# A change to a kernel

A Trainium2 kernel in raw Bass for eight cores. Each change is traced through the code before it is run; then its result is given, and at the end why.

## The inputs

From the reference program:

~~~python
D_MODEL = 1024
BATCH = 8
SEQ = 2048
DEPTH = 1
DEC_BATCH = 128
DEC_SEQ = 8
PAST_LEN = 16384
MIX_W = D_MODEL
LRU_W = MIX_W // 2
LRU_HEADS = 8
LRU_HD = LRU_W // LRU_HEADS
LRU_C = 8.0
CONV_W = 4
POOL_W = MIX_W - LRU_W
POOL_WINDOWS = (2, 4, 8, 16)
POOL_GROUPS = len(POOL_WINDOWS)
POOL_GW = POOL_W // POOL_GROUPS
POOL_BUF = max(POOL_WINDOWS) - 1
D_FF = ((8 * D_MODEL // 3 + 127) // 128) * 128
FFN_CONV_W = 3
EPS = 1e-6
def setup_inputs(seed: int = 0) -> dict:
    key = jax.random.key(seed)
    ks = iter(jax.random.split(key, 40))
    f32 = jnp.float32
    def nrm(shape, s):
        return jax.random.normal(next(ks), shape, f32) * s
    L = DEPTH
    a0 = jax.random.uniform(next(ks), (L, LRU_W), f32, 0.9, 0.999)
    s = a0 ** (1.0 / LRU_C)
    lam = jnp.log(s) - jnp.log1p(-s)
    return {
        "x_prompt": nrm((BATCH, SEQ, D_MODEL), 1.0),
        "x_sample": nrm((DEC_BATCH, DEC_SEQ, D_MODEL), 1.0),
        "c_prompt": nrm((BATCH, D_MODEL), 1.0),
        "c_sample": nrm((DEC_BATCH, D_MODEL), 1.0),
        "state_conv": nrm((L, DEC_BATCH, CONV_W - 1, LRU_W), 1.0),
        "state_lru": nrm((L, DEC_BATCH, LRU_W), 0.5),
        "state_pool": nrm((L, DEC_BATCH, POOL_BUF, POOL_W), 1.0),
        "state_ffn_conv": nrm((L, DEC_BATCH, FFN_CONV_W - 1, 2 * D_FF), 1.0),
        "w_ada": nrm((L, D_MODEL, 6 * D_MODEL), D_MODEL ** -0.5),
        "b_ada": nrm((L, 6 * D_MODEL), 0.01),
        "g_pre1": 1.0 + nrm((L, D_MODEL), 0.1),
        "w_in": nrm((L, D_MODEL, 2 * LRU_W + POOL_W), D_MODEL ** -0.5),
        "w_conv": nrm((L, CONV_W, LRU_W), CONV_W ** -0.5),
        "b_conv": nrm((L, LRU_W), 0.01),
        "w_a": nrm((L, LRU_HEADS, LRU_HD, LRU_HD), LRU_HD ** -0.5),
        "b_a": nrm((L, LRU_W), 0.01),
        "w_i": nrm((L, LRU_HEADS, LRU_HD, LRU_HD), LRU_HD ** -0.5),
        "b_i": nrm((L, LRU_W), 0.01),
        "lam": lam,
        "w_pool": nrm((L, POOL_GROUPS, POOL_GW, POOL_GW), POOL_GW ** -0.5),
        "pool_scale": 1.0 + nrm((L, POOL_W), 0.1),
        "w_out": nrm((L, LRU_W + POOL_W, D_MODEL), (LRU_W + POOL_W) ** -0.5),
        "g_post1": 1.0 + nrm((L, D_MODEL), 0.1),
        "g_pre2": 1.0 + nrm((L, D_MODEL), 0.1),
        "w_up": nrm((L, D_MODEL, 2 * D_FF), D_MODEL ** -0.5),
        "w_fconv": nrm((L, FFN_CONV_W, 2 * D_FF), FFN_CONV_W ** -0.5),
        "b_fconv": nrm((L, 2 * D_FF), 0.01),
        "w_down": nrm((L, D_FF, D_MODEL), D_FF ** -0.5),
        "g_post2": 1.0 + nrm((L, D_MODEL), 0.1),
    }
~~~

## The kernel

This version passes the check below. Parts that the changes do not touch are left out, as marked.

~~~python
import numpy as np
from contextlib import ExitStack
import concourse.bass as bass
import concourse.mybir as mybir
from concourse.bass_utils import run_bass_kernel_spmd
F32 = mybir.dt.float32
BF16 = mybir.dt.bfloat16
AF = mybir.ActivationFunctionType
ALU = mybir.AluOpType
NCORES = 8
D = 1024
SEQ = 2048
DFF = 2816
NJ = 22
TM = 512
NPT = SEQ // TM
NT = NPT + 1
# ... lines 18 to 21 left out
HS = 2 + SEQ
HB = HS + 160
HC = HB + 17
# ... lines 25 to 28 left out
V_CONV, V_GATE, V_PSC, V_FFN, V_BADA, V_INVC, NV = 0, 24, 40, 44, 220, 236, 296
SC, SL, SP_, PC, PL, PP, NSM = 0, 192, 256, 1216, 1228, 1232, 1292
# ... lines 31 to 43 left out
        self.sem = sem
        self.n = 0
    def inc(self, ins):
        ins.then_inc(self.sem, 1)
        self.n += 1
        return self.n
def nsub(k):
    return 1 if k == NPT else 4
def has(k, i=0):
    return 0 <= k < NT and i < nsub(k)
def turns(k):
    both = [(1, k + 1, 0), (1, k + 1, 1), (2, k - 1, 0), (2, k - 1, 1), (1, k + 1, 2), (1, k + 1, 3), (2, k - 1, 2), (2, k - 1, 3)]
    return [(n, t, i) for n, t, i in both if has(t, i)]
TURN = {key: n + 1 for n, key in enumerate(key for k in range(-1, NT + 1) for key in turns(k))}
def build_nc():
# ... lines 59 to 85 left out
    with ExitStack() as st:
        def at(name, off, shape, dt=F32):
            return nc.alloc_sbuf_tensor_at("sb_" + name, list(shape), dt, offset=BASE + off)
        def sem(name):
            return st.enter_context(nc.semaphore(name))
        vecs = at("vecs", 0, [128, NV])
        dvec = at("dvec", 1184, [128, 32])
# ... lines 93 to 96 left out
        stM = at("stM", 2080, [128, NSM])
# ... lines 98 to 100 left out
        w_out_sb = at("w_out_sb", 68160, [128, 8, 1024], BF16)
        wg_sb = at("wg_sb", 84544, [128, 8, 128], BF16)
        wpool_sb = at("wpool_sb", 86592, [128, 4, 128], BF16)
        SC1 = at("SC1", 87616, [128, 1024])
# ... lines 105 to 112 stand in the diff
        junk = at("junk", 137600, [128, 1024], BF16)
        hT = at("hT", 140864, [128, 8, TM], BF16)
        thr = at("thr", 149056, [128, 4, TM])
        thi = at("thi", 157248, [128, 4, TM])
# ... lines 117 to 124 stand in the diff
        stage = at("stage", 7936, [128, 2, 8, 1024], BF16)
        bada = at("bada", 40960, [12, 512])
        silu = at("silu", 2080, [128, 8, 17], BF16)
# ... lines 128 to 145 left out
        ps = st.enter_context(nc.psum_tensor("ps", [128, 8, 512], F32))
        d_vecs, d_cst, d_bada, d_sel, d_stm, d_stf = [sem("d_" + n) for n in ("vecs", "cst", "bada", "sel", "stm", "stf")]
        d_gb = [sem("d_gb%d" % i) for i in range(2)]
        d_ada = [sem("d_ada%d" % i) for i in range(2)]
        d_win = [sem("d_win%d" % i) for i in range(2)]
        d_wg, d_wpool, d_wout = sem("d_wg"), sem("d_wpool"), sem("d_wout")
        d_xn = [sem("d_xn%d" % i) for i in range(2)]
        d_x0 = [sem("d_x0%d" % i) for i in range(2)]
        d_xr = [sem("d_xr%d" % i) for i in range(2)]
        d_x1 = [sem("d_x1%d" % i) for i in range(2)]
        d_ms = [sem("d_ms%d" % i) for i in range(2)]
        d_mS1, d_mG, d_mS2 = sem("d_mS1"), sem("d_mG"), sem("d_mS2")
        d_wu = [sem("d_wu%d" % i) for i in range(4)]
        d_wdA, d_wdB, d_G2, d_so = sem("d_wdA"), sem("d_wdB"), sem("d_G2"), sem("d_so")
        d_xl = [sem("d_xl%d" % i) for i in range(4)]
        d_y = [sem("d_y%d" % i) for i in range(4)]
        d_ylast = sem("d_ylast")
        p_ada, p_bin, p_be, p_bc, p_T, p_P, p_X, p_B, p_Gt, p_Z, p_W, p_U, p_D = [
# ... lines 164 to 173 stand in the diff
            o = V_FFN + (h * NJ + j) * 4 + k
            return vecs[:, o:o + 1]
        def hb_gate(gate, q):
            return dvec[:, gate * 4 + q: gate * 4 + q + 1]
        def hcl(q):
            return dvec[:, 12 + q: 13 + q]
# ... lines 180 to 182 left out
        vg3 = vecs[:, V_GATE:V_GATE + 16].rearrange("p (q k) -> p q k", k=4)
        dv4 = dvec[:, 0:16].rearrange("p (k q) -> p k q", q=4)
        def seqs(k):
            return (128, 16, 8) if k == NPT else (TM, 1, TM)
        def v3(ap2d, k):
            return ap2d.rearrange("p (s w) -> p s w", s=seqs(k)[1])
# ... lines 189 to 197 stand in the diff
            return xs if k == NPT else xp[k * TM + i * 128: k * TM + (i + 1) * 128, :]
        def bank2(lo):
            return ps[:, lo:lo + 2, :].rearrange("p a b -> p (a b)")
        def x_rows(k, i):
            if k == 0 and i >= 2:
                return x0b[:, i - 2, :], d_x0[i - 2], 16
            return xn[:, i % 2, :], d_xn[i % 2], 16 * (2 * k + i // 2 if k else 1)
# ... lines 205 to 211 stand in the diff
        def ada_bank(pi):
            return {1: 7, 2: 4, 3: 6}.get(pi, 0)
        def wide_bank(pi):
            return {2: 2, 3: 6}.get(pi, 0)
        def last_turn(k):
            return max(TURN[key] for kk in range(-1, k + 1) for key in turns(kk))
        def u_ji(n):
            j, r = divmod(n, NT)
# ... lines 220 to 243 left out
        def pe_prog(pe):
            need = Need(pe)
            def ada(pi):
# ... lines 247 to 266 left out
                for half in range(2):
                    pe.matmul(ps[0:17, lo + half, :], lhsT=sel[:, 2 * PARTS[pi] + half, :], rhs=bada[:, :], start=True, stop=False)
                    for k in range(8):
                        ins = pe.matmul(ps[0:17, lo + half, :], lhsT=silu[:, k, :], rhs=stage[:, pi % 2, k, half * 512:(half + 1) * 512],
                                        start=False, stop=(k == 7))
                ins.then_inc(p_ada, 1)
            def shift_in(b):
# ... lines 274 to 277 left out
                for c in ((0, 1, 2, 3, 4, 5, 6, 7), (8, 9, 10, 11))[b]:
                    for k in range(8):
                        ins = pe.matmul(ps[:, (6, 0)[b], (c % 8) * 17:(c % 8 + 1) * 17], lhsT=w_in_sb[:, c, k, :], rhs=shT[:, k, :], start=(k == 0), stop=(k == 7))
                ins.then_inc(p_bin, 1)
            def bcast(pi):
                lo = wide_bank(pi)
                need(v_oh, 1)
                need(v_ada, pi + 1)
                for half in range(2):
                    ins = pe.matmul(ps[:, lo + half, :], lhsT=onerow[:, :], rhs=rt[0:17, ROWS[pi] % 2, half * 512:(half + 1) * 512], start=True, stop=True)
                ins.then_inc(p_bc, 1)
            def P(k, g):
                N = seqs(k)[0]
                need(d_win[1], 16)
                need(a_gg, 4 * k + 3 + g // 2)
                for kk in range(8):
                    ins = pe.matmul(ps[:, 2 + g, 0:N], lhsT=w_in_sb[:, 8 + g, kk, :], rhs=hT[:, kk, 0:N], start=(kk == 0), stop=(kk == 7))
                ins.then_inc(p_P, 1)
            def Q(k, q):
                N = seqs(k)[0]
                need(d_win[0], 16)
                if q < 2:
# ... lines 300 to 306 stand in the diff
                for half, sg in ((0, p_X), (1, p_B)):
                    for kk in range(8):
                        ins = pe.matmul(ps[:, 2 + 2 * (q % 2) + half, 0:N], lhsT=w_in_sb[:, 4 * half + q, kk, :], rhs=hT[:, kk, 0:N],
                                        start=(kk == 0), stop=(kk == 7))
                    ins.then_inc(sg, 1)
            def gates(k, q):
                N = seqs(k)[0]
                need(d_wg, 16)
                pe.wait_ge(g_xcb, 4 * k + q + 1)
                need(v_bin, 1)
                need(a_th, 4 * k + q)
# ... lines 318 to 336 stand in the diff
                need(a_Z, 4 * k + 4)
                need(v_mix, 4 * k + 4)
# ... lines 339 to 351 stand in the diff
                kind, k, i = key
                n = TURN[key]
                need(a_id, 1)
                if kind == 1:
                    pe.wait_ge(v_n1, sub(k, i) + 1)
                else:
                    pe.wait_ge(v_n2, sub(k, i) + 1)
                need(a_T, n - 2)
                if k == 1 and kind == 1:
                    need(v_bin, 2)
                if k == 0 and kind == 1:
                    need(a_bc, 1)
                elif key == (2, NPT, 0):
                    need(v_c, 2)
                else:
                    it = k - 1 if kind == 1 else k + 1
                    if it >= 1:
                        need(v_rw, sub(it - 1, 0) + 1)
                tb = turn_bank(n)
                slot = 2 * (kind - 1) + i % 2
                for c in range(8):
                    ins = pe.transpose(out=tb[:, c * 128:(c + 1) * 128], in_=hb[:, slot, c * 128:(c + 1) * 128], identity=identb[:])
                ins.then_inc(p_T, 1)
# ... lines 375 to 381 stand in the diff
                        ins = pe.matmul(ps[:, 4 + h, 0:17], lhsT=wu[:, 0, kk, h, :], rhs=h2T[:, kk, HB:HC], start=(kk == 0), stop=(kk == 7))
                ins.then_inc(p_be, 1)
            def U(n):
                j, i = u_ji(n)
                c0, N = u_cols(i)
                need(d_wu[j % 4], 16 * (j // 4 + 1))
                need(g_ms, 1)
                need(a_T, TURN[2, i, 3] if i < NPT else len(TURN))
# ... lines 390 to 396 stand in the diff
                if n == 3:
                    need(v_rw, NS)
                for h in range(2):
                    need(v_c, 2 * (n - 4) + h + 1)
                    if is_mixed(n - 4):
                        need(v_hs, u_ji(n - 4)[0] + 1)
                    for kk in range(8):
                        ins = pe.matmul(ps[:, 2 * (n % 4) + h, 0:N], lhsT=wu[:, j % 4, kk, h, :], rhs=h2T[:, kk, c0:c0 + N], start=(kk == 0), stop=(kk == 7))
                    ins.then_inc(p_U, 1)
            def Dn(i):
# ... lines 407 to 412 left out
                if i == NS - 1:
                    for half in range(2):
                        for j in range(NJ):
                            wd = wdA[:, j, :] if j < NWA else wdB[:, j - NWA, :]
                            ins = pe.matmul(ps[:, r + half, :], lhsT=fT[:, j, i * 128:(i + 1) * 128], rhs=wd[:, half * 512:(half + 1) * 512],
# ... lines 418 to 420 left out
                for j in range(NJ):
# ... lines 422 to 424 left out
                    for half in range(2):
                        ins = pe.matmul(ps[:, r + half, :], lhsT=fT[:, j, i * 128:(i + 1) * 128], rhs=wd[:, half * 512:(half + 1) * 512],
# ... lines 427 to 432 left out
            for k in range(NT + 1):
                if k < NT:
# ... lines 435 to 449 left out
                    P(k, 2)
                    P(k, 3)
                    if k == 0:
# ... lines 453 to 470 stand in the diff
                    bcast(3)
                    ada(4)
            shift_up()
            for n in range(4):
                U(n)
            T((2, NPT, 0))
# ... lines 477 to 480 left out
        def act_prog(act):
            need = Need(act)
            ch = Step(a_ch)
# ... lines 484 to 488 left out
            def norm1(k, i0):
                if not has(k, i0):
                    return
                n = min(2, nsub(k) - i0)
                for i in range(i0, i0 + n):
                    rows, done, cnt = x_rows(k, i)
                    need(a_ch, ch.n)
                    act.wait_ge(done, cnt)
                    c = ch.inc(act.activation(out=junk[:], in_=rows, func=AF.Square, accum_out=stat(S_N1, sub(k, i))))
                rstd(S_N1, sub(k, i0), n, c, a_r1)
            def sqW(k, i):
                if not has(k, i):
                    return
                s = sub(k, i)
                act.wait_ge(p_W, s + 1)
                need(a_ch, ch.n)
                c = ch.inc(act.activation(out=junk[:], in_=bank2(w_bank(k, i)), func=AF.Square, accum_out=stat(S_W, s)))
                rstd(S_W, s, 1, c, a_rW)
            def norm2(k, i):
                if not has(k, i):
                    return
                s = sub(k, i)
                act.wait_ge(v_x1, s + 1)
                need(a_ch, ch.n)
                c = ch.inc(act.activation(out=junk[:], in_=xr[:, i % 2, :], func=AF.Square, accum_out=stat(S_N2, s)))
                rstd(S_N2, s, 1, c, a_r2)
            def evT(key):
# ... lines 516 to 520 left out
                src = turn_bank(n).rearrange("p (c t) -> p c t", c=8)
                if kind == 1:
                    need(p_P, 4 * k)
                    act.copy(out=hT[:, :, i * 128:(i + 1) * 128], in_=src).then_inc(a_T, 1)
                elif k < NPT:
                    need(p_ada, 6)
                    c0 = 2 + k * TM + i * 128
                    act.copy(out=h2T[:, :, c0:c0 + 128], in_=src).then_inc(a_T, 1)
                else:
                    need(g_ms, 1)
                    dst = h2T[:, :, HS:HB].rearrange("p c (s w) -> p c s w", w=10)
                    for c in range(8):
                        ins = act.copy(out=dst[:, c, :, 2:10], in_=src[:, c, :].rearrange("p (s w) -> p s w", w=8))
                    ins.then_inc(a_T, 1)
            def spread(pi, dst):
                act.wait_ge(p_bc, WIDE[pi] + 1)
                act.copy(out=dst[:], in_=bank2(wide_bank(pi))).then_inc(a_bc, 1)
# ... lines 538 to 552 stand in the diff
                need(v_xc, 4 * k + q - 1)
                need(g_tc, 4 * k + q - 1)
                b = 2 + 2 * (q % 2)
                if k < NPT:
                    need(v_bin, 1)
                    act.activation(out=extc[:, q % 2, 3:3 + TM], in_=ps[:, b, :], func=AF.Identity, bias=bF[:, q, 0:1])
                else:
                    act.wait_ge(v_sb, 2 * q + 1)
# ... lines 561 to 563 left out
                act.activation(out=xc[:, q, 0:N], in_=ps[:, b, 0:N], func=AF.Identity, scale=v_conv(q, 3),
                               bias=dvec[:, 24 + q:25 + q] if k < NPT else v_conv(q, 4)).then_inc(a_xc, 1)
                act.wait_ge(p_B, 4 * k + q + 1)
                if k == NPT:
                    act.wait_ge(v_sb, 2 * q + 2)
                act.activation(out=gg[:, q, 0:N], in_=ps[:, b + 1, 0:N], func=AF.Gelu_apprx_tanh,
                               bias=bF[:, 4 + q, 0:1] if k < NPT else 0.0).then_inc(a_gg, 1)
            def tanh(k, q):
                N = seqs(k)[0]
# ... lines 573 to 576 left out
                act.activation(out=thi[:, q, 0:N], in_=ps[:, 7, 0:N], func=AF.Tanh, scale=0.5, bias=hb_gate(1, q)).then_inc(a_th, 1)
            def decay(k, q):
                if not has(k):
                    return
                N = seqs(k)[0]
                act.wait_ge(a_th, 4 * k + q + 1)
                act.activation(out=thr[:, q, 0:N], in_=thr[:, q, 0:N], func=AF.Exp, scale=hcl(q), bias=hcl(q)).then_inc(a_a, 1)
            def mult(k, p):
                if not has(k):
                    return
                N = seqs(k)[0]
                act.wait_ge(g_a2, 4 * k + 2 * p + 2)
                m = mbuf[:, 2 * p:2 * p + 2, 0:N]
                c = ch.inc(act.activation(out=m, in_=m, func=AF.Ln, scale=-1.0, bias=1.0))
                act.wait_ge(a_ch, c)
                act.activation(out=m, in_=m, func=AF.Exp, scale=0.5, bias=LOGHALF).then_inc(a_em, 1)
# ... lines 593 to 600 stand in the diff
                act.activation(out=silu[:], in_=cT, func=AF.Silu).then_inc(a_silu, 1)
                act.copy(out=identb[:], in_=cst[:, C_ID:C_ID + 128]).then_inc(a_id, 1)
            def setup2():
                act.wait_ge(d_vecs, 16)
                c = ch.inc(act.activation(out=dvec[:, 16:20], in_=vg3[:, :, 2], func=AF.Exp, scale=-1.0))
                act.wait_ge(a_ch, c)
                act.activation(out=dvec[:, 20:24], in_=dvec[:, 16:20], func=AF.Ln, scale=1.0, bias=1.0).then_inc(a_dv, 1)
            def shifted_bias(j):
# ... lines 609 to 617 left out
                for h in range(2):
                    src = ps[:, r + h, o:o + 1]
                    act.activation(out=beff[:, j % 2, h:h + 1], in_=src, func=AF.Identity, scale=wsum[:, h, j:j + 1], bias=v_ffn(h, j, 3)).then_inc(a_be, 1)
            def conv0(n):
# ... lines 622 to 624 left out
                for h in range(2):
# ... lines 626 to 628 left out
                    if i == NPT:
                        need(v_hw, j + 1)
                        bias = v_ffn(h, j, 3)
# ... lines 632 to 673 left out
            for k in range(NT):
# ... lines 675 to 680 left out
                tanh(k, 2)
                evP(k, 0)
                evP(k, 1)
# ... lines 684 to 709 stand in the diff
                evT((1, k + 1, 3))
                evT((2, k - 1, 2))
                evT((2, k - 1, 3))
# ... lines 713 to 733 left out
            act.wait_ge(v_F, NS + 1)
            act.dma_start(out=ys[:, 512:1024], in_=x1l[:, (NS - 1) % 4, 512:1024]).then_inc(d_ylast, 16)
            act.wait_ge(d_ylast, 16)
        def dve_prog(v):
            need = Need(v)
            ch = Step(v_ch)
            def setup():
# ... lines 741 to 752 stand in the diff
                v.tensor_scalar(out=dv4[:, 3, :], in0=dvec[:, 20:24], scalar1=-4.0, scalar2=None, op0=ALU.mult).then_inc(v_dv, 1)
            def ev_ada(pi):
                v.wait_ge(p_ada, pi + 1)
                lo = ada_bank(pi)
                if pi in ROWS:
                    src = ps[0:17, lo:lo + 2, :].rearrange("p a b -> p (a b)")
# ... lines 759 to 764 left out
                    if pi in (0, 3):
                        v.scalar_tensor_tensor(out=out, in0=src, scalar=1.0, in1=xr[0:17, r % 2, :], op0=ALU.add, op1=ALU.mult).then_inc(v_ada, 1)
# ... lines 767 to 770 left out
                src = ps[:, lo, 0:136].rearrange("p (c s) -> p c s", c=8)
                o = V_BADA + (0 if pi == 1 else 8)
                bias = vecs[:, o:o + 8].unsqueeze(2).to_broadcast([128, 8, 17])
                v.tensor_tensor(out=shT[:] if pi == 1 else sh2T[:], in0=src, in1=bias, op=ALU.add).then_inc(v_ada, 1)
            def ev_bin(b):
# ... lines 776 to 783 left out
                v.wait_ge(v_ch, c)
                v.tensor_tensor(out=dvec[:, 24:28], in0=dvec[:, 24:28], in1=taps[:, :, 4], op=ALU.add).then_inc(v_bin, 1)
            def seq_bias(c, bank, done, cnt):
                v.wait_ge(done, cnt)
                p3 = v3(ps[:, bank, 0:128], NPT)
                v.tensor_tensor(out=p3, in0=p3, in1=bF[:, c, 1:17].unsqueeze(2).to_broadcast([128, 16, 8]), op=ALU.add).then_inc(v_sb, 1)
            def n1(k, i):
                if not has(k, i):
# ... lines 792 to 795 left out
                else:
                    need(a_bc, 1)
# ... lines 798 to 833 stand in the diff
                x3 = v3(xc[:, q, 0:N], k)
                v.wait_ge(a_xc, 4 * k + q + 1)
                v.wait_ge(g_hc, 4 * k + q + 1)
                c = ch.inc(v.scalar_tensor_tensor(out=x3, in0=ev[:, :, 0:TS], scalar=v_conv(q, 0), in1=x3, op0=ALU.mult, op1=ALU.add))
                v.wait_ge(v_ch, c)
                c = ch.inc(v.scalar_tensor_tensor(out=x3, in0=ev[:, :, 1:1 + TS], scalar=v_conv(q, 1), in1=x3, op0=ALU.mult, op1=ALU.add))
                v.wait_ge(v_ch, c)
                v.scalar_tensor_tensor(out=x3, in0=ev[:, :, 2:2 + TS], scalar=v_conv(q, 2), in1=x3, op0=ALU.mult, op1=ALU.add).then_inc(v_xc, 1)
            def btA(k, q):
                if not has(k):
                    return
                N = seqs(k)[0]
                v.wait_ge(a_th, 4 * k + q + 1)
                need(v_xc, 4 * k + q + 1)
                ch.inc(v.scalar_tensor_tensor(out=thi[:, q, 0:N], in0=thi[:, q, 0:N], scalar=1.0, in1=xc[:, q, 0:N], op0=ALU.add, op1=ALU.mult))
            def btB(k, q):
                if not has(k):
                    return
                N, Sq, TS = seqs(k)
# ... lines 853 to 862 left out
                v.wait_ge(v_ch, c)
                ch.inc(v.tensor_tensor(out=b3[:, :, 0], in0=b3[:, :, 0], in1=tmp, op=ALU.add))
                v.memset(a3[:, :, 0], 0.0).then_inc(v_bt, 1)
            def scan(k, q):
                if not has(k):
                    return
                N = seqs(k)[0]
                v.wait_ge(v_bt, 4 * k + q + 1)
                need(g_hs, 4 * (k - 1) + q + 1)
                init = stM[:, PL + q:PL + q + 1] if k < NPT else 0.0
                v.tensor_tensor_scan(out=xc[:, q, 0:N], data0=thr[:, q, 0:N], data1=thi[:, q, 0:N], initial=init, op0=ALU.mult, op1=ALU.add).then_inc(v_hr, 1)
            def mix(k, q):
                if not has(k):
                    return
                N = seqs(k)[0]
# ... lines 878 to 884 stand in the diff
                s = sub(k, i)
                v.wait_ge(a_rW, s + 1)
                need(*((d_mG, 16) if k == NPT else (a_bc, 2)))
                if s >= 2:
                    need(v_x1, s - 1)
                else:
                    need(d_ms[i % 2], 32)
                    need(p_bc, 3)
                v.scalar_tensor_tensor(out=rt[:, i % 2, :], in0=bank2(w_bank(k, i)), scalar=stat(S_W, s), in1=G1s if k == NPT else G1[:], op0=ALU.mult, op1=ALU.mult).then_inc(v_rw, 1)
                v.wait_ge(v_rw, s + 1)
                v.wait_ge(d_xr[i % 2], 16 * (2 * k + i // 2 + 1))
                v.tensor_tensor(out=xr[:, i % 2, :], in0=rt[:, i % 2, :], in1=xr[:, i % 2, :], op=ALU.add).then_inc(v_x1, 1)
            def n2(k, i):
                if not has(k, i):
                    return
                s = sub(k, i)
                v.wait_ge(a_r2, s + 1)
                need(v_x1, s + 1)
                need(*((d_mS2, 16) if k == NPT else (a_bc, 3)))
                if s >= 2:
                    need(p_T, TURN[(2, k, i - 2) if i >= 2 else (2, k - 1, i + 2)])
                v.scalar_tensor_tensor(out=hb[:, 2 + i % 2, :], in0=xr[:, i % 2, :], scalar=stat(S_N2, s), in1=SC2s[:] if k == NPT else SC2[:], op0=ALU.mult, op1=ALU.mult).then_inc(v_n2, 1)
# ... lines 907 to 959 left out
            v.memset(stM[:, PC:NSM], 0.0).then_inc(v_init, 1)
            setup2()
            for k in range(NT):
# ... lines 963 to 967 left out
                    if k == 0 and q == 2:
                        ev_bin(1)
# ... lines 970 to 996 stand in the diff
                if k == 0:
                    ev_ada(2)
                n1(k + 1, 2)
                n1(k + 1, 3)
                n2(k - 1, 2)
                n2(k - 1, 3)
# ... lines 1003 to 1013 left out
        def pool_prog(g):
            need = Need(g)
# ... lines 1016 to 1041 stand in the diff
                if k < NPT:
                    need(g_tc, 4 * (k - 1) + q + 1)
                    src = stM[:, PC + q * 3: PC + q * 3 + 3].rearrange("p (s r) -> p s r", s=1)
                else:
                    need(d_stm, 16)
                    src = stM[:, SC + q * 48: SC + (q + 1) * 48].rearrange("p (s r) -> p s r", r=3)
                g.tensor_copy(out=conv3(k, q)[:, :, 0:3], in_=src).then_inc(g_hc, 1)
            def tail_c(k, q):
                TS = seqs(k)[2]
                g.wait_ge(a_xc, 4 * k + q + 1)
                g.wait_ge(g_hc, 4 * k + q + 1)
                if k < NPT:
                    dst = stM[:, PC + q * 3: PC + q * 3 + 3].rearrange("p (s r) -> p s r", s=1)
                else:
                    dst = stM[:, SC + q * 48: SC + (q + 1) * 48].rearrange("p (s r) -> p s r", r=3)
                g.tensor_copy(out=dst, in_=conv3(k, q)[:, :, TS:TS + 3]).then_inc(g_tc, 1)
            def xcast(k, q):
                N = seqs(k)[0]
# ... lines 1060 to 1062 left out
            def decay2(k, q):
                if not has(k):
                    return
                N = seqs(k)[0]
# ... lines 1067 to 1098 left out
            g.dma_start(out=wpool_sb[:].rearrange("p k n -> p (k n)"), in_=wpool_d).then_inc(d_wpool, 16)
            ada(2)
            ada(3)
            g.dma_start(out=w_out_sb[:].rearrange("p k n -> p (k n)"), in_=w_out).then_inc(d_wout, 16)
            for k in range(NT):
                if k == 2:
                    g.wait_ge(p_ada, 6)
                    g.wait_ge(v_ada, 5)
                    g.memset(h2T[:, :, HS:HB], 0.0)
                    for r in range(2):
                        g.tensor_scalar(out=h2T[:, :, r], in0=sh2T[:, :, 0], scalar1=-1.0, scalar2=None, op0=ALU.mult)
# ... lines 1110 to 1117 stand in the diff
                tail_c(k, 1)
                halo_c(k, 2)
                halo_c(k, 3)
                xcast(k, 2)
# ... lines 1122 to 1133 stand in the diff
                    decay2(k, q)
                if k == 0:
                    ada(5)
# ... lines 1137 to 1153 left out
        def sp_prog(sp):
# ... lines 1155 to 1225 left out
                load_xn(k + 2, 1)
            sp.wait_ge(v_bt, 4 * NT)
            sp.wait_ge(p_Gt, 4 * NT)
# ... lines 1229 to 1235 stand in the diff
            sample_rows(G2[:, 1, :], 3, d_G2)
            def load_x1(i):
                if i >= 4:
                    sp.wait_ge(d_y[i % 4], 16 * (i // 4))
# ... lines 1240 to 1242 left out
                sp.dma_start(out=x1l[:, i % 4, :], in_=x1scr[i]).then_inc(d_xl[i % 4], 16)
            for i in range(4):
                load_x1(i)
            sp.wait_ge(v_hs, NJ)
            sp.dma_start(out=st_out[:, NSM:NST], in_=stF[:].rearrange("p h j s r -> p (h j s r)")).then_inc(d_so, 16)
            for i in range(NS):
                sp.wait_ge(v_F, i + 1)
# ... lines 1250 to 1273 left out
    vecs = np.zeros((128, NV), f32)
# ... lines 1275 to 1365 left out
~~~

## The check

Each version is built for the chip and then run in the instruction-level simulator with its race detector on. The run must end, and the outputs must be finite and agree with the reference within bounds. A version can fail by a data race, a semaphore race, a deadlock, NaN or inf, wrong values, a read of memory that it has not written, or a refusal by the build. The simulator fills memory that was never written with NaN and refuses most reads of bytes that still belong to an earlier tile.

## Change 1, to the kernel above

~~~diff
--- before.py
+++ after.py
@@ -105,8 +105,8 @@
         SC2 = at("SC2", 91712, [128, 1024])
         G1 = at("G1", 95808, [128, 1024])
         hb = at("hb", 99904, [128, 4, 1024], BF16)
-        mixT = at("mixT", 108096, [128, 8, TM], BF16)
-        pzin = at("pzin", 116288, [128, 4, TM], BF16)
+        mixL = at("mixL", 108096, [128, 4, TM], BF16)
+        mixZ = at("mixZ", 112192, [128, 2, 4, TM], BF16)
         gg = at("gg", 120384, [128, 4, TM])
         xc = at("xc", 128576, [128, 4, TM])
         bF = at("bF", 136768, [128, 12, 17])
@@ -117,8 +117,11 @@
         mbuf = at("mbuf", 165440, [128, 4, TM])
         xcb = at("xcb", 173632, [128, 2, TM], BF16)
         extc = at("extc", 175680, [128, 2, 516])
-        extp = at("extp", 179808, [128, 2, 528])
-        pAB = at("pAB", 184032, [128, 2, 528])
+        pu = at("pu", 179808, [128, 4, 544], BF16)
+        wpn = at("wpn", 184160, [128, 4, 128], BF16)
+        f15 = at("f15", 185184, [128, 4, 32])
+        t15 = at("t15", 185696, [128, 2, 32])
+        pz15 = at("pz15", 185952, [128, 4, 16], BF16)
         xr = at("xr", 188256, [128, 2, 1024])
         xn = at("xn", 196448, [128, 2, 1024])
         rt = at("rt", 204640, [128, 2, 1024])
@@ -164,10 +167,10 @@
             sem("p_" + n) for n in ("ada", "bin", "be", "bc", "T", "P", "X", "B", "Gt", "Z", "W", "U", "D")]
         a_ch, a_silu, a_bc, a_be, a_dv, a_id, a_P, a_xc, a_gg, a_th, a_a, a_em, a_rW, a_r2, a_r1, a_T, a_Z, a_acc, a_gelu, a_rF = [
             sem("a_" + n) for n in ("ch", "silu", "bc", "be", "dv", "id", "P", "xc", "gg", "th", "a", "em", "rW", "r2", "r1", "T", "Z", "acc", "gelu", "rF")]
-        v_ch, v_init, v_oh, v_dv, v_ada, v_bin, v_sb, v_n1, v_xc, v_pz, v_bt, v_hr, v_mix, v_rw, v_x1, v_n2, v_hw, v_hs, v_c, v_FS, v_F = [
-            sem("v_" + n) for n in ("ch", "init", "oh", "dv", "ada", "bin", "sb", "n1", "xc", "pz", "bt", "hr", "mix", "rw", "x1", "n2", "hw", "hs", "c", "FS", "F")]
-        g_hc, g_hp, g_tc, g_tp, g_xcb, g_a2, g_hs, g_ms, g_f = [
-            sem("g_" + n) for n in ("hc", "hp", "tc", "tp", "xcb", "a2", "hs", "ms", "f")]
+        v_ch, v_init, v_oh, v_f15, v_dv, v_ada, v_bin, v_sb, v_n1, v_xc, v_pz, v_bt, v_hr, v_mix, v_rw, v_x1, v_n2, v_hw, v_hs, v_c, v_FS, v_F = [
+            sem("v_" + n) for n in ("ch", "init", "oh", "f15", "dv", "ada", "bin", "sb", "n1", "xc", "pz", "bt", "hr", "mix", "rw", "x1", "n2", "hw", "hs", "c", "FS", "F")]
+        g_hc, g_hp, g_tc, g_tp, g_wn, g_xcb, g_a2, g_hs, g_ms, g_f = [
+            sem("g_" + n) for n in ("hc", "hp", "tc", "tp", "wn", "xcb", "a2", "hs", "ms", "f")]
         def v_conv(q, k):
             return vecs[:, V_CONV + q * 6 + k: V_CONV + q * 6 + k + 1]
         def v_ffn(h, j, k):
@@ -189,9 +192,10 @@
         def conv3(k, q):
             N, Sq, TS = seqs(k)
             return v3(extc[:, q % 2, 0:Sq * (3 + TS)], k)
-        def pool3(k, g):
-            N, Sq, TS = seqs(k)
-            return v3(extp[:, g % 2, 0:Sq * (15 + TS)], k)
+        def pool_rows(k, g, shift):
+            if k < NPT:
+                return pu[:, g, 16 - shift:16 - shift + TM]
+            return pu[:, g, 0:384].rearrange("p (s w) -> p s w", w=24)[:, :, 16 - shift:24 - shift]
         def sub(k, i):
             return 4 * k + i
         def src_x(k, i):
@@ -205,7 +209,7 @@
         def turn_bank(n):
             return ps[:, n % 2, :].bitcast(BF16)
         def w_bank(k, i):
-            return 6 if k == NPT else (0, 6, 2, 4)[i]
+            return 6 if k == NPT else (0, 2, 4, 6)[i]
         PARTS = (1, 0, 2, 4, 3, 5)
         ROWS = {0: 0, 2: 1, 3: 2, 5: 3}
         WIDE = {0: 0, 2: 1, 3: 2}
@@ -300,7 +304,7 @@
                     need(a_T, max(TURN[1, k, i] for i in range(nsub(k))))
                     if k == 1:
                         need(a_bc, 2)
-                    need(v_rw, sub(k - 2, 3) + 1)
+                    need(v_rw, sub(k - 2, 1 + q) + 1)
                     need(a_P, 4 * k)
                 else:
                     need(a_gg, 4 * k + q - 1)
@@ -318,19 +322,32 @@
                 need(a_Z, 4 * k)
                 if k == 1:
                     need(a_bc, 3)
-                need(v_rw, sub(k - 2, 1) + 1)
+                need(v_rw, sub(k - 2, 3) + 1)
                 for gate in range(2):
                     ins = pe.matmul(ps[:, 6 + gate, 0:N], lhsT=wg_sb[:, 2 * q + gate, :], rhs=xcb[:, q % 2, 0:N], start=True, stop=True)
                 ins.then_inc(p_Gt, 1)
             def Z(k, g):
                 N = seqs(k)[0]
+                w = 2 ** (g + 1)
                 need(d_wpool, 16)
-                pe.wait_ge(v_pz, 4 * k + g + 1)
+                need(g_wn, 4)
+                need(g_hp, 4 * k + g + 1)
+                pe.wait_ge(a_P, 4 * k + g + 1)
                 need(a_th, 4 * k + 4)
-                if k >= 1:
-                    need(v_rw, sub(k - 1, 1) + 1)
+                need(v_rw, sub(k - 2, 3) + 1)
                 need(a_Z, 4 * k + g - 1)
-                pe.matmul(ps[:, 6 + g % 2, 0:N], lhsT=wpool_sb[:, g, :], rhs=pzin[:, g, 0:N], start=True, stop=True).then_inc(p_Z, 1)
+                bank = ps[:, 6 + g % 2, :]
+                if k == 0:
+                    need(v_pz, g + 1)
+                    pe.matmul(bank[:, 0:15], lhsT=wpool_sb[:, g, :], rhs=pz15[:, g, 0:15], start=True, stop=True)
+                    lo = 15
+                    for t in range(w):
+                        pe.matmul(bank[:, lo:N], lhsT=wpool_sb[:, g, :], rhs=pu[:, g, 16 + lo - t:16 - t + N], start=(t == 0), stop=False)
+                    pe.matmul(bank[:, lo:N], lhsT=wpn[:, g, :], rhs=pu[:, g, 16 + lo:16 + N], start=False, stop=True).then_inc(p_Z, 1)
+                    return
+                for t in range(w):
+                    pe.matmul(bank[:, 0:N], lhsT=wpool_sb[:, g, :], rhs=pool_rows(k, g, t), start=(t == 0), stop=False)
+                pe.matmul(bank[:, 0:N], lhsT=wpn[:, g, :], rhs=pool_rows(k, g, 0), start=False, stop=True).then_inc(p_Z, 1)
             def W(k, i):
                 lo = w_bank(k, i)
                 need(d_wout, 16)
@@ -339,13 +356,14 @@
                 if lo == 0:
                     need(a_T, last_turn(k))
                     need(v_ada, 6)
-                elif lo == 6:
-                    need(a_th, 4 * min(k + 1, NT - 1) + 4)
-                else:
-                    need(a_P, 4 * min(k + 1, NT - 1) + 4)
+                elif lo < 6:
+                    need(a_P, 4 * min(k + 1, NT - 1) + lo)
+                else:
+                    need(a_Z, 4 * min(k + 1, NT - 1) + 4)
                 for half in range(2):
                     for kk in range(8):
-                        ins = pe.matmul(ps[:, lo + half, :], lhsT=mixT[:, kk, i * 128:(i + 1) * 128], rhs=w_out_sb[:, kk, half * 512:(half + 1) * 512],
+                        rows = mixL[:, kk, :] if kk < 4 else mixZ[:, k % 2, kk - 4, :]
+                        ins = pe.matmul(ps[:, lo + half, :], lhsT=rows[:, i * 128:(i + 1) * 128], rhs=w_out_sb[:, kk, half * 512:(half + 1) * 512],
                                         start=(kk == 0), stop=(kk == 7))
                 ins.then_inc(p_W, 1)
             def T(key):
@@ -375,7 +393,7 @@
             def shift_up():
                 need(d_wu[0], 16)
                 need(g_ms, 1)
-                need(v_rw, sub(NPT - 1, 3) + 1)
+                need(v_rw, sub(NPT - 1, 2) + 1)
                 need(a_P, 4 * NT)
                 for h in range(2):
                     for kk in range(8):
@@ -390,7 +408,7 @@
                 if n == 0:
                     need(a_T, TURN[2, NPT - 1, 3])
                 if n == 1:
-                    need(v_rw, sub(NPT - 1, 3) + 1)
+                    need(v_rw, sub(NPT - 1, 1) + 1)
                     need(a_P, 4 * NT)
                 if n == 2:
                     need(a_be, 3)
@@ -453,18 +471,17 @@
                         ada(2)
                     if k == 1:
                         ada(5)
-                for i in range(4):
+                for i in (0, 1):
                     if has(k - 1, i):
                         W(k - 1, i)
                 if k < NT:
-                    first = [key for key in turns(k) if key[2] < 2]
-                    rest = [key for key in turns(k) if key[2] >= 2]
-                    for key in first:
-                        T(key)
                     for g in range(4):
                         Z(k, g)
-                    for key in rest:
-                        T(key)
+                for i in (2, 3):
+                    if has(k - 1, i):
+                        W(k - 1, i)
+                for key in turns(k):
+                    T(key)
                 if k == 0:
                     bcast(2)
                     ada(3)
@@ -538,15 +555,23 @@
             def evP(k, g):
                 N, Sq, TS = seqs(k)
                 act.wait_ge(p_P, 4 * k + g + 1)
-                need(v_pz, 4 * k + g - 1)
-                need(g_tp, 4 * k + g - 1)
-                need(v_init, 1)
+                need(g_hp, 4 * k + g + 1)
+                src = ps[:, 2 + g, 0:N]
                 if k < NPT:
                     need(v_bin, 2)
-                    act.activation(out=extp[:, g % 2, 15:15 + TM], in_=ps[:, 2 + g, :], func=AF.Identity, bias=bF[:, 8 + g, 0:1]).then_inc(a_P, 1)
+                    shift = bF[:, 8 + g, 0:1]
+                    if k == 0:
+                        need(v_f15, 1)
+                        act.activation(out=f15[:, g, 16:32], in_=src[:, 0:16], func=AF.Identity, bias=shift)
+                    if k == NPT - 1:
+                        need(v_init, 1)
+                        act.activation(out=stM[:, PP + g * 15:PP + (g + 1) * 15], in_=src[:, TM - 15:TM], func=AF.Identity, bias=shift)
+                    act.activation(out=pool_rows(k, g, 0), in_=src, func=AF.Identity, bias=shift).then_inc(a_P, 1)
                 else:
                     act.wait_ge(v_sb, 8 + g + 1)
-                    act.copy(out=pool3(k, g)[:, :, 15:15 + TS], in_=v3(ps[:, 2 + g, 0:N], k)).then_inc(a_P, 1)
+                    need(g_tp, g + 1)
+                    act.copy(out=stM[:, SP_ + g * 240: SP_ + (g + 1) * 240].rearrange("p (s r) -> p s r", r=15)[:, :, 7:15], in_=v3(src, k))
+                    act.copy(out=pool_rows(k, g, 0), in_=v3(src, k)).then_inc(a_P, 1)
             def evQ(k, q):
                 N, Sq, TS = seqs(k)
                 act.wait_ge(p_X, 4 * k + q + 1)
@@ -593,8 +618,8 @@
             def evZ(k, g):
                 N = seqs(k)[0]
                 act.wait_ge(p_Z, 4 * k + g + 1)
-                need(p_W, sub(k - 1, nsub(max(k - 1, 0)) - 1) + 1)
-                act.activation(out=mixT[:, 4 + g, 0:N], in_=ps[:, 6 + g % 2, 0:N], func=AF.Identity, scale=vecs[:, V_PSC + g: V_PSC + g + 1]).then_inc(a_Z, 1)
+                need(p_W, sub(k - 2, 3) + 1)
+                act.activation(out=mixZ[:, k % 2, g, 0:N], in_=ps[:, 6 + g % 2, 0:N], func=AF.Identity, scale=dvec[:, 28 + g: 29 + g]).then_inc(a_Z, 1)
             def setup():
                 act.wait_ge(d_cst, 16)
                 cT = cst[:, C_CT:C_CT + 136].rearrange("p (k s) -> p k s", k=8)
@@ -684,26 +709,24 @@
                 tanh(k, 3)
                 evP(k, 2)
                 evP(k, 3)
-                decay(k, 0)
-                decay(k, 1)
+                for q in range(4):
+                    decay(k, q)
                 sqW(k - 1, 0)
-                decay(k, 2)
-                decay(k, 3)
+                mult(k, 0)
                 sqW(k - 1, 1)
-                mult(k, 0)
+                mult(k, 1)
                 norm1(k + 1, 0)
-                mult(k, 1)
+                for g in range(4):
+                    evZ(k, g)
+                sqW(k - 1, 2)
+                norm2(k - 1, 0)
                 evT((1, k + 1, 0))
                 evT((1, k + 1, 1))
-                norm2(k - 1, 0)
+                sqW(k - 1, 3)
                 norm2(k - 1, 1)
-                sqW(k - 1, 2)
-                norm1(k + 1, 2)
-                sqW(k - 1, 3)
                 evT((2, k - 1, 0))
                 evT((2, k - 1, 1))
-                for g in range(4):
-                    evZ(k, g)
+                norm1(k + 1, 2)
                 norm2(k - 1, 2)
                 norm2(k - 1, 3)
                 evT((1, k + 1, 2))
@@ -741,12 +764,15 @@
                 c = ch.inc(v.memset(onerow[:], 0.0))
                 v.wait_ge(v_ch, c)
                 v.memset(onerow[0:1, :], 1.0).then_inc(v_oh, 1)
+                v.memset(f15[:], 0.0).then_inc(v_f15, 1)
             def setup2():
                 v.wait_ge(d_vecs, 16)
                 taps = vecs[:, V_FFN:V_FFN + 176].rearrange("p (h j k) -> p h j k", h=2, k=4)
                 c = ch.inc(v.tensor_tensor(out=wsum[:], in0=taps[:, :, :, 0], in1=taps[:, :, :, 1], op=ALU.add))
                 v.wait_ge(v_ch, c)
                 v.tensor_tensor(out=wsum[:], in0=wsum[:], in1=taps[:, :, :, 2], op=ALU.add)
+                for g in range(4):
+                    v.tensor_scalar(out=dvec[:, 28 + g:29 + g], in0=vecs[:, V_PSC + g:V_PSC + g + 1], scalar1=1.0 / 2 ** (g + 1), scalar2=None, op0=ALU.mult)
                 v.tensor_scalar(out=dv4[:, 0, :], in0=vg3[:, :, 0], scalar1=0.5, scalar2=None, op0=ALU.mult)
                 v.tensor_scalar(out=dv4[:, 1, :], in0=vg3[:, :, 1], scalar1=0.5, scalar2=None, op0=ALU.mult).then_inc(v_dv, 1)
                 v.wait_ge(a_dv, 1)
@@ -798,36 +824,25 @@
                 if sub(k, i) >= 2:
                     need(p_T, TURN[(1, k, i - 2) if i >= 2 else (1, k - 1, i + 2)])
                 v.scalar_tensor_tensor(out=hb[:, i % 2, :], in0=x_rows(k, i)[0], scalar=stat(S_N1, sub(k, i)), in1=SC1[:], op0=ALU.mult, op1=ALU.mult).then_inc(v_n1, 1)
-            def pool_adds(k, g):
-                N, Sq, TS = seqs(k)
+            def pool_first(g):
                 w = 2 ** (g + 1)
-                W = 15 + TS
-                e3 = pool3(k, g)
-                v.wait_ge(a_P, 4 * k + g + 1)
-                v.wait_ge(g_hp, 4 * k + g + 1)
-                need(v_ch, ch.n)
-                need(v_pz, 4 * k + g)
-                cur = e3
+                v.wait_ge(a_P, g + 1)
+                need(v_pz, g)
+                cur = f15[:, g, :]
                 lo = 16 - w
                 for l in range(1, g + 2):
                     sh = 2 ** (l - 1)
                     lo = lo + sh
-                    n3 = v3(pAB[:, l % 2, 0:Sq * W], k)
-                    c = ch.inc(v.tensor_tensor(out=n3[:, :, lo:W], in0=cur[:, :, lo:W], in1=cur[:, :, lo - sh:W - sh], op=ALU.add))
+                    nxt = t15[:, l % 2, :]
+                    c = ch.inc(v.tensor_tensor(out=nxt[:, lo:32], in0=cur[:, lo:32], in1=cur[:, lo - sh:32 - sh], op=ALU.add))
                     v.wait_ge(v_ch, c)
-                    cur = n3
-                need(p_Z, 4 * (k - 1) + g + 1)
-                ins = v.scalar_tensor_tensor(out=v3(pzin[:, g, 0:N], k), in0=cur[:, :, 15:15 + TS], scalar=1.0 / w, in1=e3[:, :, 15:15 + TS],
-                                             op0=ALU.mult, op1=ALU.subtract)
-                if k > 0:
-                    ins.then_inc(v_pz, 1)
-                    return
-                c = ch.inc(ins)
+                    cur = nxt
+                t = t15[:, g % 2, 0:15]
+                c = ch.inc(v.tensor_tensor(out=t, in0=cur[:, 16:31], in1=vecs[:, V_INVC + g * 15: V_INVC + (g + 1) * 15], op=ALU.mult))
                 v.wait_ge(v_ch, c)
-                p15 = pAB[:, g % 2, 0:15]
-                c = ch.inc(v.tensor_tensor(out=p15, in0=cur[:, 0, 15:30], in1=vecs[:, V_INVC + g * 15: V_INVC + (g + 1) * 15], op=ALU.mult))
+                c = ch.inc(v.tensor_tensor(out=t, in0=t, in1=f15[:, g, 16:31], op=ALU.subtract))
                 v.wait_ge(v_ch, c)
-                v.tensor_tensor(out=pzin[:, g, 0:15], in0=p15, in1=e3[:, 0, 15:30], op=ALU.subtract).then_inc(v_pz, 1)
+                v.tensor_scalar(out=pz15[:, g, 0:15], in0=t, scalar1=float(w), scalar2=None, op0=ALU.mult).then_inc(v_pz, 1)
             def conv(k, q):
                 N, Sq, TS = seqs(k)
                 ev = conv3(k, q)
@@ -878,7 +893,7 @@
                 v.wait_ge(v_hr, 4 * k + q + 1)
                 need(a_gg, 4 * k + q + 1)
                 need(p_W, sub(k - 1, nsub(max(k - 1, 0)) - 1) + 1)
-                v.tensor_tensor(out=mixT[:, q, 0:N], in0=xc[:, q, 0:N], in1=gg[:, q, 0:N], op=ALU.mult).then_inc(v_mix, 1)
+                v.tensor_tensor(out=mixL[:, q, 0:N], in0=xc[:, q, 0:N], in1=gg[:, q, 0:N], op=ALU.mult).then_inc(v_mix, 1)
             def resid(k, i):
                 if not has(k, i):
                     return
@@ -970,27 +985,28 @@
                 if k == NPT:
                     for g in range(4):
                         seq_bias(8 + g, 2 + g, p_P, 4 * k + g + 1)
-                for g in range(4):
-                    pool_adds(k, g)
+                if k == 0:
+                    for g in range(4):
+                        pool_first(g)
+                for q in range(4):
+                    btA(k, q)
                 if k == 1:
                     ev_ada(5)
                 resid(k - 1, 0)
-                for q in range(4):
-                    btA(k, q)
-                resid(k - 1, 1)
                 btB(k, 0)
                 btB(k, 1)
                 scan(k, 0)
                 scan(k, 1)
+                resid(k - 1, 1)
                 n1(k + 1, 0)
                 n1(k + 1, 1)
                 btB(k, 2)
                 btB(k, 3)
-                n2(k - 1, 0)
-                n2(k - 1, 1)
                 scan(k, 2)
                 scan(k, 3)
+                n2(k - 1, 0)
                 resid(k - 1, 2)
+                n2(k - 1, 1)
                 resid(k - 1, 3)
                 for q in range(4):
                     mix(k, q)
@@ -1016,26 +1032,23 @@
             def ada(pi):
                 need(p_ada, pi - 1)
                 g.dma_start(out=stage[:, pi % 2], in_=w_ada[PARTS[pi]].rearrange("k p n -> p k n")).then_inc(d_ada[pi % 2], 16)
+            def neg_pool(c):
+                need(d_wpool, 16)
+                g.tensor_scalar(out=wpn[:, c, :], in0=wpool_sb[:, c, :], scalar1=-float(2 ** (c + 1)), scalar2=None, op0=ALU.mult).then_inc(g_wn, 1)
             def halo_p(k, c):
-                need(v_init, 1)
-                need(v_pz, 4 * k + c - 1)
+                if k == 0:
+                    g.memset(pu[:, c, 0:16], 0.0).then_inc(g_hp, 1)
+                    return
+                need(p_Z, 4 * (k - 1) + c + 1)
                 if k < NPT:
-                    need(g_tp, 4 * (k - 1) + c + 1)
-                    src = stM[:, PP + c * 15: PP + (c + 1) * 15].rearrange("p (s r) -> p s r", s=1)
-                else:
-                    need(d_stm, 16)
-                    need(g_tp, 4 * k + c - 1)
-                    src = stM[:, SP_ + c * 240: SP_ + (c + 1) * 240].rearrange("p (s r) -> p s r", r=15)
-                g.tensor_copy(out=pool3(k, c)[:, :, 0:15], in_=src).then_inc(g_hp, 1)
-            def tail_p(k, c):
-                TS = seqs(k)[2]
-                g.wait_ge(a_P, 4 * k + c + 1)
+                    need(a_P, 4 * (k - 1) + c + 1)
+                    g.tensor_copy(out=pu[:, c, 1:16], in_=pu[:, c, TM + 1:TM + 16]).then_inc(g_hp, 1)
+                    return
+                need(d_stm, 16)
+                st3 = stM[:, SP_ + c * 240: SP_ + (c + 1) * 240].rearrange("p (s r) -> p s r", r=15)
+                g.tensor_copy(out=pu[:, c, 0:384].rearrange("p (s w) -> p s w", w=24)[:, :, 1:16], in_=st3).then_inc(g_hp, 1)
                 g.wait_ge(g_hp, 4 * k + c + 1)
-                if k < NPT:
-                    dst = stM[:, PP + c * 15: PP + (c + 1) * 15].rearrange("p (s r) -> p s r", s=1)
-                else:
-                    dst = stM[:, SP_ + c * 240: SP_ + (c + 1) * 240].rearrange("p (s r) -> p s r", r=15)
-                g.tensor_copy(out=dst, in_=pool3(k, c)[:, :, TS:TS + 15]).then_inc(g_tp, 1)
+                g.tensor_copy(out=st3[:, :, 0:7], in_=st3[:, :, 8:15]).then_inc(g_tp, 1)
             def halo_c(k, q):
                 need(v_init, 1)
                 need(v_xc, 4 * k + q - 1)
@@ -1110,8 +1123,8 @@
                     g.tensor_copy(out=h2T[:, :, HB:HC], in_=sh2T[:]).then_inc(g_ms, 1)
                 halo_c(k, 0)
                 halo_c(k, 1)
-                halo_p(k, 0)
-                halo_p(k, 1)
+                for c in range(4):
+                    halo_p(k, c)
                 xcast(k, 0)
                 tail_c(k, 0)
                 xcast(k, 1)
@@ -1122,12 +1135,9 @@
                 tail_c(k, 2)
                 xcast(k, 3)
                 tail_c(k, 3)
-                tail_p(k, 0)
-                tail_p(k, 1)
-                halo_p(k, 2)
-                halo_p(k, 3)
-                tail_p(k, 2)
-                tail_p(k, 3)
+                if k == 0:
+                    for c in range(4):
+                        neg_pool(c)
                 if k == 0:
                     ada(4)
                 for q in range(4):
@@ -1229,7 +1239,7 @@
             sp.wait_ge(g_tc, 4 * NT)
             sp.dma_start(out=stF[:].rearrange("p h j s r -> p (h j s r)"), in_=stf_in).then_inc(d_stf, 16)
             sp.wait_ge(g_hs, 4 * NT)
-            sp.wait_ge(g_tp, 4 * NT)
+            sp.wait_ge(a_P, 4 * NT)
             sp.dma_start(out=st_out[:, 0:NSM], in_=stM[:]).then_inc(d_so, 16)
             sp.wait_ge(p_U, 2 * NU)
             sp.dma_start(out=G2[:, 0, :], in_=modscr[3, 0:1, :].to_broadcast([128, D])).then_inc(d_G2, 16)
~~~

### Trace

1. Hunks in order.
- Buffers: mixT and pzin become mixL (108096, 4096 B) and mixZ (112192, 8192 B). extp and pAB become pu, wpn, f15, t15, pz15.
- Semaphores: v_f15 and g_wn are added. `pool_rows` replaces `pool3`. `w_bank` becomes (0,2,4,6).
- PE: waits change in Q, gates, Z, W, shift_up and U; Z accumulates w+1 matmuls; the tile loop is reordered.
- ACT: evP, evZ and the loop order change.
- DVE: f15 memset, dvec 28:32, `pool_first`, loop order.
- Pool: neg_pool, halo_p; tail_p is removed.
- SP: g_tp becomes a_P before the state store.

2. Layout. mixL ends at 112192 and mixZ at 120384, where gg starts. pu takes 4*544*2 = 4352, so 179808 to 184160. wpn ends at 185184, f15 (512 B) at 185696, t15 (256 B) at 185952, pz15 (128 B) at 186080, below xr at 188256. dvec has 32 columns; 24:28 is the conv bias and 28:32 is new. No overlap.

3. pool_rows. For a prompt tile, `16 - shift` to `16 - shift + 512` holds rows t - shift. Shift 15 starts at column 1, and halo_p fills 1:16 from TM+1:TM+16 = 513..527, the last 15 of 16..527. For the sample tile, 16 rows of width 24 hold the halo at 1:16 and new rows at 16:24. Shift t reads 16-t:24-t. Correct.

4. Pooling value. Z sums w shifted products and adds wpn = -w*wpool, giving w*(mean - x)Wp; evZ scales by psc/w from dvec 28+g. For k=0, pz15 is w*(sum*invc - x), consistent. In the first-tile matmul `pu[:, g, 16 + lo - t:16 - t + N]` has length 512-15 = 497, matching `bank[:, lo:N]`.

5. has_written bits at k=0. The Trainium skill's PSUM page says a start clears the bits of the whole bank. The first matmul (0:15, start and stop) completes its group; the second start on 15:N clears bits but not data. Columns 0:15 are not accumulated again. Closed.

6. f15: `v.memset(f15[:], 0.0)` precedes ACT's write of 16:32, held by v_f15. pool_first for l=1..g+1: lo = 16-w+1 and upward, final lo = 15. For g=3: lo=1, 3, 7, 15, reading from 0. Each level reads only what the previous wrote: level 2 reads from lo - sh = 1. Fine. t is `t15[:, g % 2]`, while cur is index (g+1)%2; distinct. The next g waits v_pz g, and its a_P wait is after the ACT f15 write on the in-order ACT queue; the increment rides a later ACT instruction. Does completion of that later one cover the earlier f15 write? The skill calls ACT strict FIFO, and the existing kernel relies on the same form (extc then a_xc in evQ, the eight copies with one inc in evT). Closed.

7. dvec 28:32 is written by DVE before v_dv's increments. evZ has no printed wait on v_dv, but hb_gate values read by tanh come from that same setup2, and a_th precedes: tanh lies before evZ in ACT order, and its wait is in lines 573 to 576, left out. Moreover evZ at k=0 follows p_Z, which needs v_pz, a DVE instruction after setup2 in program order. Closed by `need(v_pz, g + 1)`.

8. Pool order. halo_p(0,c) memsets, g_hp = c+1. At k≥1, halo_p needs p_Z of the previous tile, so pu's readers are done, and, for k < NPT, a_P of the previous tile. The copy reads 513..527 and evP(k) waits g_hp 4k+g+1 before overwriting. Z waits both g_hp and a_P. wpn: `need(g_wn, 4)`, issued after xcast and tail_c for q 2 and 3.

9. Deadlock question at k≥1: halo_p for all four c now stands before xcast(k,0), and needs p_Z of tile k-1. Z(k-1) needs a_P, a_th of k-1 and v_rw sub(k-3,3). PE reaches Z(k-1) after W(k-2,0..1). None needs Pool's tile k. For k=0: neg_pool stands after the xcasts, which need a_xc; PE issues P, Q, gates before Z; fine. neg_pool waits d_wpool, whose DMA precedes on the same Pool queue. ada(4) and ada(5) come later; ada(4) needs p_ada 3, PE's ada(2), which is printed before the Z loop. Good.

10. PSUM banks. With w_bank (0,2,4,6), W(k-1,0) uses banks 0,1; W1 uses 2,3; W2 uses 4,5; W3 uses 6,7. Z(k) uses 6,7, so W3 needs a_Z 4*(k)+4, the branch `else`. For `lo < 6`, a_P count is 4k+lo: lo=2 gives P banks 2,3; lo=4 gives 4,5, all four. evP(k,0..1) frees 2,3. Were P's banks last? Q's use of banks 2..5 is before: P(k,0) must follow those. For k = NPT, W uses bank 6 with a_Z 4*min(NT, NT-1)+4 = 4*NT. Fine, and W(NPT,0) also follows W(NPT-1,3) in bank 6: gates have v_rw sub(k-2,3), but W(NPT,0) must wait for resid(NPT-1,3). PE reaches W(NPT,0) after T(2,NPT-1,*) , which needs v_n2, after v_x1, after v_rw. Closed.

11. Bank 0 of W0 needs a_T through last_turn(k); bank 0 transposes need v_rw sub(it-1,0)+1. In the new order transposes at k come after W(k-1,0). For (1,k+1): it = k, sub(k-1,0): right. For (2,k-1): it = k, same. Closed.

12. Q(k,q<2) writes banks 2,3 for q=0 and 4,5 for q=1. Needs v_rw sub(k-2,1+q)+1: W(k-2,1) for 2,3 and W(k-2,2) for 4,5. Right. At k=NPT+1 no Q. P needs banks 2..5 after a_gg. gates and Z need sub(k-2,3): the last user of 6,7. shift_up (4,5): sub(NPT-1,2); U n=1 (2,3): sub(NPT-1,1); n=3 needs NS.

13. ada_bank and wide_bank: parts use banks 7, 4, 6, 0, 2. At k=0 after T, bcast(2) uses 2,3, ada(3) uses 6,7, bcast(3) 6,7, and Q(1) needs a_bc 2, gates a_bc 3. bcast(2) at banks 2,3 follows P(0)'s evP, formerly guaranteed on PE by `v_pz` through Z; now Z waits a_P directly for all g. ada(3) in banks 6,7, after Z(0,2) and Z(0,3) whose evZ must have read them. Formerly T(rest) followed Z, likewise now all T follow Z. Lines 247 to 266 hold ada's waits and are left out; do the printed T's cover evZ(0)? T of tile 0 needs a_T n-2, and in ACT order evT((1,1,0)) now follows evZ(0,*). With four turns at k=0, T(1,1,2) needs evT(1,1,0), which follows evZ. Completion of that evT is after evZ on FIFO ACT. Closed better than before.

14. Deadlock across ACT, DVE, PE at a middle k. ACT: sqW0 (p_W from W0: needs a_T earlier, v_mix of k-1) fine. mult needs g_a2 and so decay. sqW1 needs W1: a_P 4k+2, done. evZ(k): Z on PE after W1, before W2; needs a_th. mixZ has two halves; evZ needs p_W sub(k-2,3)+1. sqW2 needs W2, a_P done. norm2(k-1,0) needs v_x1, DVE resid(k-1,0), needing a_rW from sqW0. evT(1,k+1,0) needs n1 on DVE: after scans 0,1 (mult done) and resid(k-1,1) (sqW1 rstd done). norm1(k+1,0) is before. PE T comes after W3, needing a_Z 4k+4, done by evZ.

15. ACT sqW3 stands after evT((1,k+1,1)); PE's order in T is (1,·,0),(1,·,1),(2,k-1,0),(2,k-1,1), and so on. T(2,k-1,0) needs v_n2, DVE n2(k-1,0), needing a_r2 from norm2 0, before. n2(k-1,1) stands after resid(k-1,2), which needs a_rW for sub 2 from sqW2 (before). resid(k-1,2) also needs v_x1 s-1 and d_xr. Does the xr refill need something? The store of xr slot 0 to x1scr and reload by SP need n2 done, perhaps; n2(k-1,0) precedes resid(k-1,2). resid(k-1,3) overwrites slot 1, after n2(k-1,1). norm2(k-1,1) needs v_x1 sub1. Closed.

16. rt reuse: resid(k-1,2) writes rt slot 0 with v_x1 s-1. xr reads are ordered by d_xr, SP lines left out.

17. norm1(k+1,2) now stands after evT((2,k-1,1)), needing d_xn for refilled xn rows; SP's load needs v_n1 for rows 0,1 and possibly a_r1; n1(k+1,0..1) are earlier on DVE. evT((2,k-1,1)) needs n2(k-1,1), after resid 2, needing nothing of norm1(·,2). No cycle.

18. k=NT drain: only W and T(2,NPT..). At k=NPT, turns are (2,NPT-1,*). mixL: mix(k) needs p_W of all k-1 sub tiles, DVE after resid(k-1,3). W3(k-1) precedes. Fine. At k=0 `need(v_rw, negative)` closes.

19. State of sample tile: evP writes stM SP_ columns 7:15 per sequence; Pool copies 8:15 to 0:7, after g_hp read 0:15. `need(g_tp, g + 1)` orders ACT's write after Pool's read. The Pool copy's own ranges: reads 8..14, writes 0..6; disjoint. The store by SP waits `a_P, 4*NT`, and a_P at NPT implies g_tp. The stM copy by ACT has no own increment, covered by FIFO as in step 6. stM PP at k=3 by ACT needs v_init, since `v.memset(stM[:, PC:NSM])` covers PP.

20. Does the SP_ write meet the silu alias at 2080 or the stm DMA? halo_p needs d_stm, and a_P follows. In k=0, pu is at 179808, outside stage (7936 to 40704). Closed.

21. Precision and rate: pu is bf16, so sums of 16 bf16 products plus -16 times x cancel: the identical bf16 x is used on both sides, and wpn = power of two times bf16 is exact. Error per row is ordinary bf16 rounding of inputs. psc scaling 1/w restores it. Acceptable. ACT writes to f15 and stM keep fp32.

22. Legality: Pool's instructions touch SBUF only; matmul operands are bf16; sample rhs of 16 by 8 strided runs into contiguous N=128 output has equal counts. v3 of `src` on ACT gives [128,16,8] to [128,16,8]. evP's f15 write and pu write both read PSUM. `seq_bias` precedes for the sample: v_sb 8+g+1.

23. Weighing. The riskiest new access is Pool's halo copy in pu against Z's reads and evP's overwrite; `need(p_Z, 4 * (k - 1) + c + 1)` and `need(g_hp, 4 * k + g + 1)` close it. No fault is found in the printed lines; the remaining doubt is left-out SP and ada waits. The forecast is a pass.

Verdict before the run: it passes the check (chance of passing: 75 in 100).

### Result

The version deadlocked.

~~~text
DeadlockException: Deadlock detected!
simulate(): machine quiescent with 5 timeline(s) still parked — deadlock:
  Core 0: DVE waits for ACT, ACT waits for PE, PE waits for DVE.
  Core 0: DVE is stuck at I-7317 (EventSemaphore, just before kernel.py:908): a_rW (Sem170) is 16 and must be >= 17. ACT I-5565 (Activation, kernel.py:505) would add 1, but comes 10 instructions after I-5555, where ACT is stuck.
  Core 0: ACT is stuck at I-5555 (EventSemaphore, just before kernel.py:642): p_be (Sem147) is 0 and must be >= 1. PE I-1895 (Matmult, kernel.py:400) would add 1, but comes 29 instructions after I-1866, where PE is stuck.
  Core 0: PE is stuck at I-1866 (EventSemaphore, just before kernel.py:391): v_n2 (Sem194) is 16 and must be >= 17. DVE I-7335 (TensorScalarPtr, kernel.py:921) would add 1, but comes 18 instructions after I-7317, where DVE is stuck.
  Core 0: SP is stuck at I-9319 (EventSemaphore, just before kernel.py:1185): v_x1 (Sem193) is 16 and must be >= 17. DVE I-7322 (TensorTensor, kernel.py:911) would add 1, but comes 5 instructions after I-7317, where DVE is stuck.
  Core 0: PL is stuck at I-8813 (EventSemaphore, just before kernel.py:1156): d_x10 (Sem121) is 128 and must be >= 144. SP I-9320 (DMACopy, kernel.py:1185) would add 16, but comes 1 instruction after I-9319, where SP is stuck.
~~~

## Trying a fix

The PE waits for `v_n2` at least 17, the count of `n2(NPT, 0)`, in `T((2, NPT, 0))`, while `shift_up`, whose matmul adds to `p_be`, still lies ahead. Change 1 merged the two turn loops into `for key in turns(k): T(key)` and took it out of `if k < NT:`. At k = NT = 5, `turns(5)` yields exactly (2, 4, 0), so that turn is issued before `shift_up()`, and again after the four `U(n)`. ACT needs `p_be` 1 before the instruction that would raise `a_rW` to 17; DVE needs that count in `resid` before `n2` can raise `v_n2` to 17. The ring is closed. Step 18 accepted this drain turn. The repair must leave the last turn to its one call after `U(n)`. Restoring the guard does that; the loops over W need only `has`.

~~~diff
--- before.py
+++ after.py
@@ -481,6 +481,7 @@
                     if has(k - 1, i):
                         W(k - 1, i)
-                for key in turns(k):
-                    T(key)
+                if k < NT:
+                    for key in turns(k):
+                        T(key)
                 if k == 0:
                     bcast(2)
~~~

With the guard back, k = NT issues only `W(NPT, 0)`, then `shift_up` raises `p_be`, ACT reaches the sample tile's `a_rW`, and the turn runs once, with one `p_T` increment. `W(NPT, 0)` in banks 6 and 7 still follows the turns of tile NPT - 1. No wait or byte is added. What remains is the tail that never ran: left-out buffers of the second phase may lie over `pu` or `mixZ`, with waits meant for the old tiles. Chance of passing: 74 in 100.

The patched version passed the check.

The run confirms the cause: with the guard back the check passes, and the tail that the forecast doubted raised no fault; the patched version was not run on a chip. The patch cures the fault by removing the early, extra issue of `T((2, NPT, 0))`. It silences no check and adds no wait. It gives up nothing of the change, because the merged turn loop still follows every W of its trip at each k below NT (at k = 0 there is none). The printed lines show no other loop to mend.

## Why change 1 failed

Each engine passes its waits in program order, so an instruction that raises a count must not stand behind a wait that depends on that count. The rule comes from the code and the message. Before the change, `if k < NT:` kept the last turn out of the drain trip. A chip would most likely hang too, since the Trainium skill's page on debugging hangs names unsatisfiable semaphore waits as a cause; not run.

The trace in hindsight. Step 18 went wrong. It wrote "k=NT drain: only W and T(2,NPT..)", so it saw the transpose in the drain trip, then moved on to `mixL` without asking whether the old loop issued it there. The removed `for key in first:` and `for key in rest:` both stood under `if k < NT:`.

A printed line inside `T` gives a second warning. `elif key == (2, NPT, 0): need(v_c, 2)` asks for the count that `U(4)` also waits for, by `need(v_c, 2 * (n - 4) + h + 1)`, before it reuses the two banks of `U(0)`. An issue before `U(0)` would therefore likely stay blocked even if `v_n2` were met; the line that raises `v_c` is left out.

Steps 14 and 15 looked for wait cycles only at a middle k. Step 23's finding that no fault is in the printed lines falls with step 18.

To carry over. When a loop moves out of a guard such as `if k < NT:`, evaluate its generator for the trips the guard used to exclude, and look for a later explicit call that already issues the same item.
